# A change to a kernel

A Trainium2 kernel in raw Bass. Each change is traced through the code before it is run; then its result is given, and at the end why.

## The inputs

From the reference program:

~~~python
D_MODEL = 1024
BATCH = 1
SEQ = 256
DEPTH = 2
EPS = 1e-6
D_FF = -(-8 * D_MODEL // (3 * 256)) * 256
POOL_WINDOWS = (2, 4, 8, 16)
POOL_WIDTH = D_MODEL // 2
POOL_GROUP = POOL_WIDTH // len(POOL_WINDOWS)
HGRN_HEADS = 4
HGRN_DK = 128
HGRN_DV = (D_MODEL // 2) // HGRN_HEADS
HGRN_CHUNK = 64
HGRN_KW = HGRN_HEADS * HGRN_DK
HGRN_VW = HGRN_HEADS * HGRN_DV
HYB_IN = POOL_WIDTH + 2 * HGRN_KW + 2 * HGRN_VW
HYB_OUT = POOL_WIDTH + HGRN_VW
DIL_GROUPS = ((128, 1), (512, 4), (2048, 16))
ATT_HEADS_PER_GROUP = 8
ATT_HEAD_DIM = 64
ATT_GROUP_WIDTH = ATT_HEADS_PER_GROUP * ATT_HEAD_DIM
N_ATT_HEADS = len(DIL_GROUPS) * ATT_HEADS_PER_GROUP
ATT_QKV = 3 * len(DIL_GROUPS) * ATT_GROUP_WIDTH
ATT_OUT = ATT_GROUP_WIDTH
REL_BUCKETS = 32
REL_MAX_DIST = 2048
N_HYB = (DEPTH + 1) // 2
N_ATT = DEPTH // 2
HEAD_DIM = 128
BLOCK = 128
GRID_W = 64
NEG_INF = -1e30
RET_HEADS = D_MODEL // 256
RET_DK = 128
RET_DV = 256
RET_CHUNK = 128
RET_THETA = 10000.0
SWA_KV_HEADS = 2
def setup_inputs(seed=0):
    out = dict(first_inputs(seed))
    for name, value in second_inputs(seed + 1).items():
        if name != "x":
            out[name + "_2"] = value
    return out
def setup_inputs(seed=0):
    import zlib
    import numpy as np
    out = dict(_drawn_inputs(seed))
    spreads = {}
    factors = {'ret_norm_2': 4.264,
     'swa_q_norm_2': 8.0,
     'swa_k_norm_2': 8.0,
     'swa_sink_2': 8.0,
     'ax_q_norm_2': 8.0,
     'ax_k_norm_2': 8.0}
    for name, (base, spread) in spreads.items():
        noise = np.random.default_rng([zlib.crc32(name.encode()), seed]).standard_normal(out[name].shape)
        drawn = base * np.exp(spread * noise) if base else spread * noise
        out[name] = __import__('jax').numpy.asarray(drawn.astype(out[name].dtype))
    for name, factor in factors.items():
        out[name] = (out[name] * factor).astype(out[name].dtype)
    return out
~~~

## The kernel

This version passes the check below. Parts that the changes do not touch are left out, as marked.

~~~python
from contextlib import ExitStack
import concourse.bass as bass
from concourse import mybir
F32 = mybir.dt.float32
F32R = mybir.dt.float32r
ALU = mybir.AluOpType
ACT = mybir.ActivationFunctionType
AX = mybir.AxisListType.X
P = 128
S = 256
D = 1024
KD = D // P
# ... lines 13 to 21 left out
HL = 4
NM = 8
DG, DH, DE = 3, 8, 64
DIL_SCALE = DE ** -0.5
HEAD_SCALE = P ** -0.5
VLEN_DIL, VLEN_SWA = 384, 512
PHASES = [("hyb_in", 10), ("hyb_out", 4), ("ffn0", 3 * NG1), ("qkv", 18), ("att_out", 2), ("ffn1", 3 * NG1),
          ("even_in", 18), ("even_out", 8), ("mlp0", 2 * NG2), ("odd_in", 6), ("odd_out", 4), ("mlp1", 2 * NG2)]
FIRST, _n = {}, 0
# ... lines 31 to 37 stand in the diff
    FIRST[_name] = _n
    _n += _k
LOADS = _n
HALVES = 2 * LOADS
BLOCK0 = {"hyb_in": 0, "qkv": 5, "even_in": 14, "odd_in": 23}
# ... lines 43 to 50 left out
lb_done att_zero gg_zero cols_in const_in wrow_in0 wrow_in1 grow_in sil_c ada_in0 ada_in1 ada_in2 ada_in3 ada_step ada_used gates_sum gates_ready x_in
raw_in0 raw_in1 raw_in2 raw_in3 raw_in4 raw_in5 hi_ready lo_ready pe_used y_bank
ssq_y mean_y root_y y_gated x_ready x_half ssq_x mean_x root_x xn_ready diag_ready mod_ready turned h32_ready hhi_ready hlo_ready
proj_free
gate_sum val_sum gate_ready hid_ready hhid_hi hhid_lo
msum mrelu mhid mhid_hi mhid_lo
band_in lb_step lb_act pool_d pool_dc pool_y pool_yc
# ... lines 58 to 66 left out
def program(nc, t):
    with ExitStack() as ctx:
# ... lines 69 to 72 left out
        def sb(stack, name, shape, dt=F32):
            return stack.enter_context(nc.sbuf_tensor(name, shape, dt))
        ps = ctx.enter_context(nc.psum_tensor("ps", [P, 8, 512], F32))
# ... lines 76 to 79 left out
        x = sb(ctx, "x", [P, 2, D])
        hboth = sb(ctx, "hboth", [P, 2, KD, S], F32R)
# ... lines 82 to 84 left out
        ident = sb(ctx, "ident", [P, P])
        ones = sb(ctx, "ones", [P, P])
        scol = sb(ctx, "scol", [P, 8, KD])
        shcol = sb(ctx, "shcol", [P, 8, KD])
        sc = sb(ctx, "sc", [P, KD])
        stat = sb(ctx, "stat", [P, 16])
        small = sb(ctx, "small", [P, 6, 16])
        diag = sb(ctx, "diag", [P, P])
        with ExitStack() as first:
            ada_ring = sb(first, "ada_ring", [P, 4, D])
            acc_a = sb(first, "acc_a", [P, D])
            scrow = sb(first, "scrow", [P, D])
            gg = sb(first, "gg", [P, 2, D])
            grow = sb(first, "grow", [P, D])
# ... lines 99 to 104 stand in the diff
            with ExitStack() as r:
                sb(r, "skew1", [P, 8])
                tmp1 = sb(r, "tmp1", [P, 2, 512])
                hid1 = sb(r, "hid1", [P, 2, 512])
                acc_b = sb(r, "acc_b", [P, 2 * 512])
                hidhi1 = sb(r, "hidhi1", [P, 2, 512], F32R)
                hidlo1 = sb(r, "hidlo1", [P, 2, 512], F32R)
            with ExitStack() as r:
                f1 = sb(r, "f1", [P, 12, S])
# ... lines 114 to 125 stand in the diff
                tok2 = sb(r, "tok2", [P, 2, 1536])
                dbias = sb(r, "dbias", [P, 2, DG, S])
                prob2 = sb(r, "prob2", [P, 2, 2, 9 * P])
        with ExitStack() as r:
            xn2 = sb(r, "xn2", [P, 2, D])
# ... lines 131 to 160 left out
        def flat(bank, n=2):
            return ps[:, bank:bank + n, :].rearrange("p a b -> p (a b)")
# ... lines 163 to 170 left out
        def bcast(ap, n):
            return ap.unsqueeze(1).to_broadcast([ap.shape[0], n, ap.shape[1]])
# ... lines 173 to 203 left out
        def splits_after(j, k):
            if j == 0:
                return [(k + 1) // 2] if k in (1, 3, 5) else []
            at = (3, 7) if j % 2 == 0 else (7, 7)
# ... lines 208 to 260 left out
        HYB = [("A", 0, 0), ("B", 1024, 4), ("B", 512, 0), ("A", 1536, 512), ("B", 2048, 8)]
# ... lines 262 to 269 left out
        def _(sp):
            def ring_free(at):
                if at - RAW in ADA_AT:
                    sp.wait_ge(s["ada_used"], ADA_AT.index(at - RAW) + 1)
                elif at >= RAW:
                    sp.wait_ge(s["lo_ready"], 2 * HYB_AT.index(at - RAW) + 2)
# ... lines 276 to 287 left out
            def load(n, it, src):
                ap, k = src
                if isinstance(it, int) and max(EARLY, len(HYB_AT)) <= n < FIRST["ffn0"]:
                    sp.wait_ge(s["lo_ready"], 2 * (n - EARLY) + 2)
                if isinstance(it, int) and n < RAW + len(HYB_AT):
                    ring_free(ring(n))
                else:
                    sp.wait_ge(s["lo_ready"], 2 * (n - RAW) + 2 + 12 * it)
                dst = raw[:, slot(n), :].rearrange("p (k n) -> p k n", k=k)
                sp.dma_start(dst, ap).then_inc(raw_in[slot(n)], 16)
            def proj(n, w, blocks, it=0, step=0):
                for b, (_, col0, _) in enumerate(blocks):
                    for kh in range(2):
                        load(n + 2 * b + kh, it, src_cols(w, col0 + step * it, kh))
            def swiglu(n, layer):
# ... lines 303 to 305 left out
                with sp.Fori(0, (NG1 - 1) // 2) as i:
# ... lines 307 to 311 left out
            def mlp(n, layer, iters):
                wi, wo = up2[layer], down2[layer]
                load(n, 0, src_up(wi, 0))
                with sp.Fori(0, iters) as i:
                    for j in range(3):
                        load(n + 1 + 2 * j, i, src_up(wi, (3 * i + j + 1) * GW))
                        load(n + 2 + 2 * j, i, src_down(wo, (3 * i + j) * GW))
                for g in range(3 * iters, NG2):
# ... lines 320 to 332 stand in the diff
            sp.wait_ge(ada_in[3], 16 * 5)
            swiglu(FIRST["ffn0"], 0)
            with sp.Fori(0, 2) as i:
                proj(FIRST["qkv"], t["att_w_qkv"][0], QKV_B, i, 1536)
            proj(FIRST["qkv"] + 12, t["att_w_qkv"][0], QKV_A)
# ... lines 338 to 340 left out
            proj(FIRST["even_in"], t["w_in_even_2"][0], EVEN)
# ... lines 342 to 345 left out
            proj(FIRST["odd_in"] + 1, t["w_in_odd_2"][0], ODD_Q)
# ... lines 347 to 350 left out
            for i, (tt, c) in enumerate(((0, slice(0, 512)), (0, slice(512, D)), (1, slice(0, 512)),
                                         (1, slice(512, 768)), (1, slice(768, D)))):
                sp.wait_ge(s["x_ready"], 4 * 7 + i + 1)
                sp.dma_start(t["out"][0, tt * P:(tt + 1) * P, c], x[:, tt, c]).then_inc(s["out_done"], 16)
            sp.wait_ge(s["out_done"], 16 * 5)
        @block.gpsimd
        def _(pool):
# ... lines 358 to 361 left out
            def gate_rows(j, ks):
                for k in ks:
                    ada_load(GATE_ITEMS[j] + k, t["ada_w"][j // 2, j % 2][k * P:(k + 1) * P, 2 * D:])
# ... lines 365 to 367 left out
            def bias_row(j):
                if j < 2:
                    pool.wait_ge(s["gg_zero"], 1)
                    pool.dma_start(gg[0:1, j, :], row_of(t["ada_b"][j // 2, j % 2, 2 * D:], D)[0:1, :]) \
                        .then_inc(s[f"wrow_in{j}"], 16)
                    return
                pool.dma_start(gg[:, j % 2, :], row_of(t["ada_b"][j // 2, j % 2, 2 * D:], D)) \
                    .then_inc(s[f"wrow_in{j % 2}"], 16)
            def gain_row(j):
                if j:
                    pool.wait_ge(s["gates_ready"], j)
                pool.dma_start(grow[:, :], row_of(t["norm_post"][j // 2, j % 2], D)).then_inc(s["grow_in"], 16)
            pool.memset(att1[:, :, :], 0.0).then_inc(s["att_zero"], 1)
# ... lines 381 to 387 stand in the diff
            gate_rows(1, range(4))
            gain_row(1)
            gate_rows(1, range(4, 8))
            mod_rows(2, range(16))
# ... lines 392 to 402 left out
            pool.wait_ge(s["vec_out"], 32)
# ... lines 404 to 406 left out
                src = bass.AP(t["vec_dil"].tensor, t["vec_dil"].offset + h * VLEN_DIL,
                              [[1, P], [DH * VLEN_DIL, DG], [1, S]])
# ... lines 409 to 417 left out
                src = bass.AP(t["vec_swa"].tensor, t["vec_swa"].offset + h * VLEN_SWA, [[1, P], [1, 3 * P]])
# ... lines 419 to 423 left out
        def _(act):
            A = nc.scalar
            def split(H, it=0):
                if isinstance(it, int) and H >= HALVES:
                    return
                n, h = H // 2, H % 2
                if h == 0:
                    act.wait_ge(raw_in[slot(n)], in_count(n) + 16 * it)
                if H >= 4:
                    act.wait_ge(s["pe_used"], H - 3 + 12 * it)
                A.copy(whi[:, H % 4, :], raw[:, slot(n), h * HALF:(h + 1) * HALF]).then_inc(s["hi_ready"], 1)
            def evac(b, done, kind, dst, f, tok, it=0, per=0):
                act.wait_ge(s["pe_used"], done + 12 * it)
                pair = pair_of(b)
                if kind == "B":
                    out = f[:, bass.ds(dst + per * it, 4), :].rearrange("p a (i t) -> p a i t", i=2)
                    A.copy(out, unpaired(flat(pair), 4)).then_inc(s["proj_free"], 1)
                elif kind == "A":
                    A.copy(tok[:, :, dst:dst + 512].rearrange("p a (i t) -> p a i t", i=2),
                           unpaired(flat(pair), 2)).then_inc(s["proj_free"], 1)
                else:
                    A.copy(f[:, dst[0]:dst[0] + 2, :].rearrange("p a (i t) -> p a i t", i=2),
                           unpaired(ps[:, pair, :], 2))
                    A.copy(tok[:, :, dst[1]:dst[1] + 256].rearrange("p a (i t) -> p a i t", i=2),
                           unpaired(ps[:, pair + 1, :], 2)) \
                        .then_inc(s["proj_free"], 1)
            def proj(name, blocks, f, tok, at=0, it=0, per=0, last=None):
                for b, (kind, _, dst) in enumerate(blocks):
                    for q in range(4):
                        if b == last and q == 3:
                            evac(BLOCK0[name] + at + b, 2 * FIRST[name] + 4 * (at + b + 1), kind, dst, f, tok, it, per)
                        split(2 * (FIRST[name] + 2 * (at + b)) + 4 + q, it)
                    if b != last:
                        evac(BLOCK0[name] + at + b, 2 * FIRST[name] + 4 * (at + b + 1), kind, dst, f, tok, it, per)
# ... lines 458 to 460 left out
            def rsqrt(dst, src, scale, sem_ln, n_ln, sem_r):
                A.activation(dst, src, ACT.Ln, bias=eps[:, 0:1], scale=scale).then_inc(sem_ln, 1)
                act.wait_ge(sem_ln, n_ln)
                A.activation(dst, dst, ACT.Exp, scale=-0.5).then_inc(sem_r, 1)
            def tables(name):
                A.preload_act_table_set(name)
            LN_EXP, SILU = "natural_log_exp_and_others", "silu_and_others"
            eps = small[:, 5, 0:1]
            small_n = [0]
            def square_y(p, i):
                c = slice((i % 2) * 512, (i % 2 + 1) * 512)
                y_ready(act, p, i)
                A.activation(xn_of(p)[0][:, i // 2, c], ps[:, 4 + i, :], ACT.Square,
                             accum_out=stat[:, i:i + 1]).then_inc(s["ssq_y"], 1)
            def square_x(j, i):
# ... lines 476 to 479 left out
                else:
                    act.wait_ge(s["x_ready"], 4 * (j - 1) + i + 1) if j else act.wait_ge(s["x_in"], 16)
                A.activation(xn_of(j)[0][:, i // 2, c], x[:, i // 2, c], ACT.Square,
                             accum_out=stat[:, 4 + i:5 + i]).then_inc(s["ssq_x"], 1)
            def root(dst, half, total, sem_mean, n, sem_root):
                act.wait_ge(s[sem_mean], n)
                small_n[0] += 1
                A.activation(dst, half, ACT.Ln, bias=total, scale=1.0 / D).then_inc(s["act_step"], 1)
                act.wait_ge(s["act_step"], small_n[0])
                A.activation(dst, dst, ACT.Exp, scale=-0.5).then_inc(s[sem_root], 1)
            def root_y(p, tt):
                act.wait_ge(s["ssq_y"], 4 * p + 2 * tt + 2)
                root(small[:, 5, 1 + tt:2 + tt], stat[:, 2 * tt + 1:2 * tt + 2], small[:, 5, 5 + tt:6 + tt],
                     "mean_y", 2 * p + tt + 1, "root_y")
# ... lines 494 to 500 stand in the diff
                    square_y(j - 1, 1)
                    root_y(j - 1, 0)
                    square_y(j - 1, 2)
                    if j != 3:
                        square_x(j, 0)
                    square_y(j - 1, 3)
                    root_y(j - 1, 1)
                    if j == 3:
                        square_x(j, 0)
                else:
                    square_x(j, 0)
                square_x(j, 1)
                root_x(j, 0)
                square_x(j, 2)
                square_x(j, 3)
                root_x(j, 1)
            def pre(j):
                if j < 4:
                    act.wait_ge(s["mod_ready"], KD + j)
                for k in range(KD):
                    if j < 4 and k % 2:
                        act.wait_ge(s["h32_ready"], 4 * (j - 1) + k // 2 + 1)
                        A.copy(hhi[:, k, :], h32_slot(j, k)).then_inc(s["hhi_ready"], 1)
                    elif j < 4:
# ... lines 525 to 527 left out
                        A.activation(h32_slot(j, k), turned_ps(j, k), ACT.Identity, bias=shcol[:, j, k:k + 1],
                                     scale=scol[:, j, k:k + 1])
                        A.activation(hhi[:, k, :], turned_ps(j, k), ACT.Identity, bias=shcol[:, j, k:k + 1],
                                     scale=scol[:, j, k:k + 1]).then_inc(s["hhi_ready"], 1)
                    else:
                        act.wait_ge(s["turned"], 8 * j + bank_last(j, k) + 1)
                        A.activation(hhi[:, k, :], turned_ps(j, k), ACT.Copy,
                                     scale=scol[:, j, k:k + 1]).then_inc(s["hhi_ready"], 1)
                    for H in splits_after(j, k):
                        split(H)
            def swiglu(n, call):
                H0, G = 2 * n, NG1 * call
                def body(g, it=0, before=range(2), after=range(2, 6)):
# ... lines 541 to 550 left out
                    A.copy(hidhi1[:, g % 2, :], hid1[:, g % 2, :]).then_inc(s["hhid_hi"], 1)
# ... lines 552 to 564 left out
            def swiglu_summed(n):
# ... lines 566 to 569 left out
                def high(g, it=0):
# ... lines 571 to 573 left out
                    A.copy(hidhi1[:, g % 2, :], hid1[:, g % 2, :]).then_inc(s["hhid_hi"], 1)
# ... lines 575 to 602 left out
            def mlp(n, call, iters):
                H0, G = 2 * n, NG2 * call
                def body(g, it=0, splits=range(4)):
# ... lines 606 to 611 left out
                    A.activation(hid2[:, g % 3, :], tmp2[:, g % 3, :], ACT.Square).then_inc(s["mhid"], 1)
                    A.activation(hidhi2[:, g % 3, :], tmp2[:, g % 3, :], ACT.Square).then_inc(s["mhid_hi"], 1)
# ... lines 614 to 618 left out
                    body(g)
                with act.Fori(1, iters) as i:
                    for g in range(3):
                        body(g, i)
# ... lines 623 to 649 stand in the diff
                if k >= 4:
                    act.wait_ge(s["hlo_ready"], k - 3)
                A.activation(h32_slot(0, k), turned_ps(0, k), ACT.Identity, bias=shcol[:, 0, k:k + 1],
# ... lines 653 to 692 stand in the diff
                             scale=col("pool_scale", g)).then_inc(s["pool_yc"], 1)
            def level_copies(lv):
                (q4, k4), (qn, kn), _ = hgrn_level(lv)
                act.wait_ge(s["hg_prep"], 2)
# ... lines 697 to 700 left out
                A.copy(qn[:, :, 0, :], q4[:, :, 0, :])
                A.copy(kn[:, :, 1, :], k4[:, :, 1, :]).then_inc(s["hg_copied"], 1)
            def merge_blocks(lv):
# ... lines 704 to 706 left out
                scores = flat(hgrn_bank(lv)).rearrange("p (a b) -> p a b", a=8)
                for i in range(P // (2 * m)):
                    r, c = slice(2 * m * i, 2 * m * i + m), slice(2 * m * i + m, 2 * m * (i + 1))
                    ins = A.copy(att1[r, :, c], scores[r, :, c])
                ins.then_inc(s["hg_merged"], 1)
# ... lines 712 to 725 left out
            act.wait_ge(s["hg_scores"], NM + 1)
            A.copy(att1o[:, :, :].rearrange("p a b -> p (a b)"), ps[:, 2, :]).then_inc(s["hg_merged"], 1)
            act.wait_ge(s["proj_free"], 5)
            A.activation(fl[:, 2048:3072], fl[:, 2048:3072], ACT.Silu).then_inc(s["sig_ready"], 1)
# ... lines 730 to 755 left out
            def dl_exp(p, hd, tt):
                a, n, k = (0, 768, 4 * p + 2 * hd) if tt else (768, 384, 4 * p + 2 * hd + 1)
                act.wait_ge(s["dl_z"], k + 1)
                A.activation(prob2[:, p % 2, hd, a:a + n], prob2[:, p % 2, hd, a:a + n], ACT.Exp, scale=-1.0,
                             bias=small[:, 0, k:k + 1], accum_out=small[:, 1, k:k + 1]).then_inc(s["dl_e"], 1)
            def dl_copy(p, i):
                j0, j1 = dl_unit(i)
                act.wait_ge(s["dl_t"], 5 * p + i + 1)
                A.copy(pt2[:, j0 * P:j1 * P], dl_turned(p, i)).then_inc(s["dl_tc"], 1)
            def dl_hi(p):
                act.wait_ge(s["dl_y"], p + 1)
                A.copy(hhi[:, p, :], yd).then_inc(s["dl_yhi"], 1)
# ... lines 768 to 803 left out
            def sw_square(i):
                act.wait_ge(s["proj_free"], 15 + (i + 1) // 2)
# ... lines 806 to 814 left out
            def sw_khi(i):
                act.wait_ge(s["nr_done"], i + 1)
                A.copy(qkhi[:, i, :], f3l[:, SWA_CHUNKS[i]:SWA_CHUNKS[i] + 512]).then_inc(s["qkv_hi"], 1)
            def sw_exp(h):
                act.wait_ge(s["sw_z"], 2 * h + 2)
                for u in range(2):
                    p = prob3[:, h % 3, u * S:(u + 1) * S]
                    A.activation(p, p, ACT.Exp, scale=-1.0, bias=small[:, 0, 2 * h + u:2 * h + u + 1],
                                 accum_out=small[:, 1, 2 * h + u:2 * h + u + 1]).then_inc(s["sw_e"], 1)
                A.activation(small[:, 3, 2 * h:2 * h + 2], small[:, 0, 2 * h:2 * h + 2], ACT.Exp,
                             bias=sinkt[:, h:h + 1]).then_inc(s["sw_sink"], 1)
            def sw_copy(h):
# ... lines 827 to 829 left out
                A.copy(pt3[:, h % 2, :], ps[:, 2, :]).then_inc(s["sw_tc"], 1)
            def sw_yhi(i):
                act.wait_ge(s["sw_o"], 2 * i + 2)
                A.copy(yhi3[:, 2 * i:2 * i + 2, :].rearrange("p a b -> p (a b)"), ps[:, 3, :]).then_inc(s["sw_hi"], 1)
# ... lines 834 to 836 left out
            def ret_square(h):
# ... lines 838 to 840 left out
                A.activation(sq3[:, h % 2, :], ps[:, 2, :], ACT.Square).then_inc(s["rt_sq"], 1)
# ... lines 842 to 859 left out
            A.activation(lgam[:, 2, :], lgam[:, 1, :], ACT.Exp).then_inc(s["act_step"], 1)
            small_n[0] += 1
            act.wait_ge(s["act_step"], small_n[0])
            A.activation(lgam[:, 3, :], lgam[:, 2, :], ACT.Ln, bias=1.0).then_inc(s["dec_ready"], 1)
# ... lines 864 to 987 left out
            def ax_exp(h):
# ... lines 989 to 991 left out
                for u in range(2):
                    A.activation(prob3[:, h % 3, u * S:(u + 1) * S], ps[:, h % 2, u * S:(u + 1) * S], ACT.Exp,
                                 bias=small[:, 0, 2 * h + u:2 * h + u + 1],
                                 accum_out=small[:, 1, 2 * h + u:2 * h + u + 1]).then_inc(s["ax_e"], 1)
# ... lines 996 to 1073 left out
        def _(dve):
            V = nc.vector
            steps = [0]
            def link(ins):
                steps[0] += 1
                ins.then_inc(s["dve_step"], 1)
                dve.wait_ge(s["dve_step"], steps[0])
            def split(H, it=0):
                if isinstance(it, int) and H >= HALVES:
                    return
                n, h = H // 2, H % 2
                dve.wait_ge(s["hi_ready"], H + 1 + 12 * it)
                V.tensor_tensor(wlo[:, H % 4, :], raw[:, slot(n), h * HALF:(h + 1) * HALF],
                                whi[:, H % 4, :].bitcast(F32), ALU.subtract).then_inc(s["lo_ready"], 1)
# ... lines 1088 to 1090 left out
            def gate_items(j, acc, ks):
                for k in ks:
                    l = GATE_ITEMS[j] + k
                    row = ada_landed(l)
                    if k == 0 and j < 2:
                        dve.wait_ge(s[f"wrow_in{j}"], 16)
                        ins = V.scalar_tensor_tensor(out=acc[:, :], in0=row, scalar=sc[:, k:k + 1], in1=gg[:, j, :],
                                                     op0=ALU.mult, op1=ALU.add)
                    elif k == 0:
                        ins = V.tensor_scalar(acc[:, :], row, sc[:, k:k + 1], None, ALU.mult)
                    else:
                        dve.wait_ge(s["ada_step"], l)
                        ins = V.scalar_tensor_tensor(out=acc[:, :], in0=row, scalar=sc[:, k:k + 1], in1=acc[:, :],
                                                     op0=ALU.mult, op1=ALU.add)
                    ins.then_inc(s["ada_step"], 1)
# ... lines 1106 to 1109 left out
            def col_items(j, cs):
                for c in cs:
                    l = COL_ITEMS[j] + c
                    weighted_row(ada_landed(l), j, c).then_inc(s["ada_step"], 1)
                    if c == 15:
                        dve.wait_ge(s["ada_step"], l + 1)
                        V.tensor_tensor(scol[:, j, :], scol[:, j, :], col("g_pre", 8 * j, 8), ALU.mult) \
                            .then_inc(s["mod_ready"], 1)
            def first_chunk(k):
                at = ADA_AT[k]
# ... lines 1120 to 1151 left out
            def mean_x(j, tt):
                dve.wait_ge(s["ssq_x"], 4 * j + 2 * tt + 1)
                V.tensor_scalar(small[:, 5, 7 + tt:8 + tt], stat[:, 4 + 2 * tt:5 + 2 * tt], 1.0 / D, EPS, ALU.mult,
                                ALU.add).then_inc(s["mean_x"], 1)
# ... lines 1156 to 1179 left out
            def total_x(j):
# ... lines 1181 to 1183 left out
                V.tensor_tensor_reduce(out=xn_of(j)[0][:, 1, 768:D], in0=x[:, 1, 768:D], in1=x[:, 1, 768:D],
                                       scale=1.0 / D, scalar=stat[:, 8:9], op0=ALU.mult, op1=ALU.add,
                                       accum_out=small[:, 5, 8:9]).then_inc(s["mean_x"], 1)
# ... lines 1187 to 1196 left out
            def scaled_x(j):
                dve.wait_ge(s["root_x"], 2 * j + 1)
                V.tensor_scalar(xn_of(j)[0][:, 0, :], x[:, 0, :], r_x[:, 0:1], None, ALU.mult) \
                    .then_inc(s["xn_ready"], 1)
            def scaled_diag(j, tt):
                dve.wait_ge(s["root_x"], 2 * j + tt + 1)
                V.tensor_scalar(diag[:, :], ident[:, :], r_x[:, tt:tt + 1], None, ALU.mult) \
                    .then_inc(s["diag_ready"], 1)
            def scaled_x1(j):
                dve.wait_ge(s["root_x"], 2 * j + 2)
# ... lines 1207 to 1241 left out
            def pre(j):
# ... lines 1243 to 1248 left out
                if j < 4:
                    dve.wait_ge(s["mod_ready"], KD + j)
# ... lines 1251 to 1265 left out
            def proj(name, blocks, at=0, it=0):
                for b in range(len(blocks)):
                    for q in range(4):
                        split(2 * (FIRST[name] + 2 * (at + b)) + 4 + q, it)
# ... lines 1270 to 1381 left out
                    for g in range(3):
                        body(g, i)
                for g in range(3 * iters, NG2):
                    body(g, 0, SPLITS.get(g, range(4)))
# ... lines 1386 to 1414 stand in the diff
                first_low(k)
            lbt = small[:, 4, :]
            dve.wait_ge(s["lb_act"], 1)
            link(V.reciprocal(lbt[:, 0:4], stat[:, 12:16]))
            link(V.tensor_tensor(lbt[:, 4:8], stat[:, 12:16], lbt[:, 0:4], ALU.mult))
            link(V.tensor_tensor(lbt[:, 0:4], lbt[:, 4:8], lbt[:, 4:8], ALU.subtract))
            link(V.tensor_scalar(lbt[:, 0:4], lbt[:, 0:4], 0.0, None, ALU.max))
            V.tensor_scalar(lbt[:, 4:8], lbt[:, 0:4], -1.0, 1.0, ALU.mult, ALU.add).then_inc(s["lb_done"], 1)
            QG = bandqk[:, 0:1024]
# ... lines 1424 to 1437 stand in the diff
            tot = [fl[:, 1024:2048], tot2[:, :]]
            def merge(lv):
                dve.wait_ge(s["hg_scores"], lv + 1)
                if lv:
# ... lines 1442 to 1447 stand in the diff
            def level(lv):
                (q4, k4), (qn, kn), nb = hgrn_level(lv)
                m = 2 ** lv // 2
                if lv == 1:
                    dve.wait_ge(s["hg_prep"], 2)
# ... lines 1453 to 1458 left out
                V.tensor_tensor(qn[:, :, 1, :], q4[:, :, 1, :], t3[:, :, 0:1].to_broadcast([P, nb, m]), ALU.mult)
                V.tensor_tensor(kn[:, :, 0, :], k4[:, :, 0, :], t3[:, :, 1:2].to_broadcast([P, nb, m]), ALU.mult)
# ... lines 1461 to 1480 left out
            dve.wait_ge(s["sig_ready"], 4)
            for c in range(2):
# ... lines 1483 to 1487 left out
                V.tensor_tensor(yv, yv, fl[:, 2048 + 512 * c:2560 + 512 * c], ALU.mult).then_inc(s["hg_fin"], 1)
# ... lines 1489 to 1512 left out
            def dl_scores(p, hd):
# ... lines 1514 to 1518 left out
                for tt, a, n in ((1, 0, 768), (0, 768, 384)):
# ... lines 1520 to 1524 left out
                    V.tensor_tensor_reduce(out=out.rearrange("p (g s) -> p g s", g=DG), in0=src, in1=win,
                                           scale=-DIL_SCALE, scalar=3.0e38, op0=ALU.add, op1=ALU.min,
                                           accum_out=small[:, 0, k:k + 1]).then_inc(s["dl_z"], 1)
# ... lines 1528 to 1531 left out
            def dl_rcp(p):
                dve.wait_ge(s["dl_e"], 4 * p + 4)
                V.reciprocal(small[:, 2, 4 * p:4 * p + 4], small[:, 1, 4 * p:4 * p + 4]).then_inc(s["dl_r"], 1)
# ... lines 1535 to 1586 left out
            def sw_scores(h):
# ... lines 1588 to 1592 left out
                for u in range(2):
                    win = bass.AP(full.tensor, full.offset + 3 * P - 1 - u * P, [list(full.ap[0]), [-1, S]])
                    V.tensor_tensor_reduce(out=prob3[:, h % 3, u * S:(u + 1) * S], in0=ps[:, h % 2, u * S:(u + 1) * S],
                                           in1=win, scale=-1.0, scalar=nsink[:, h:h + 1], op0=ALU.add, op1=ALU.min,
                                           accum_out=small[:, 0, 2 * h + u:2 * h + u + 1]).then_inc(s["sw_z"], 1)
            def sw_divide(h):
# ... lines 1599 to 1603 left out
                for u in range(2):
                    p = prob3[:, h % 3, u * S:(u + 1) * S]
                    ins = V.tensor_scalar(p, p, small[:, 4, 2 * h + u:2 * h + u + 1], None, ALU.mult)
                ins.then_inc(s["sw_pn"], 1)
# ... lines 1608 to 1620 left out
            def ret_rope(u):
                f = f3l[:, S * u:S * (u + 1)]
                c, r = rs3[:, 0, 0:S], rs3[:, 1, 0:S]
                dve.wait_ge(s["proj_free"], 18 + u // 4)
# ... lines 1625 to 1797 left out
            def ax_divide(h):
                dve.wait_ge(s["ax_e"], 2 * h + 2)
                link(V.reciprocal(small[:, 4, 2 * h:2 * h + 2], small[:, 1, 2 * h:2 * h + 2]))
                for u in range(2):
                    p = prob3[:, h % 3, u * S:(u + 1) * S]
                    ins = V.tensor_scalar(p, p, small[:, 4, 2 * h + u:2 * h + u + 1], None, ALU.mult)
# ... lines 1804 to 1872 left out
        def _(pe):
            def mm(out, lhsT, rhs, first=True, last=True):
                return pe.matmul(out, lhsT, rhs, start=first, stop=last, skip_group_check=True)
# ... lines 1876 to 1889 left out
            def proj(name, blocks, at=0, it=0, j=None):
                for i, (kind, _, _) in enumerate(blocks):
                    b = BLOCK0[name] + at + i
                    pair = pair_of(b)
                    H0 = 2 * (FIRST[name] + 2 * (at + i))
                    if b >= 3:
                        pe.wait_ge(s["proj_free"], free_for(b) + 3 * it)
                    for h in range(4):
                        proj_half(kind, pair, H0 + h, h, it, j if i == 0 else None)
# ... lines 1899 to 1997 left out
            def turn(j, warm=0):
# ... lines 1999 to 2009 left out
                if j < 4:
                    pe.wait_ge(s["diag_ready"], j + 1)
                    for k in range(KD):
                        mm(turned_ps(j, k)[:, P:S], x[:, 1, k * P:(k + 1) * P], diag[:, :]).then_inc(s["turned"], 1)
# ... lines 2014 to 2066 left out
            def mlp(n, call, j, iters):
# ... lines 2068 to 2083 left out
                with pe.Fori(1, iters) as i:
                    for g in range(3):
                        body(g, i)
                for g in range(3 * iters, NG2):
# ... lines 2088 to 2094 stand in the diff
                for tt in range(2):
                    ts = slice(tt * P, (tt + 1) * P)
                    three(ps[:, tt, :], hhi[:, k, ts], hlo[:, k, ts], paired(wh[:, 0, :]), paired(wl[:, 0, :]),
                          k == 0, k == KD - 1)
                for ft in range(4):
                    c = slice(ft * P, (ft + 1) * P)
                    m = three(ps[:, 2 + ft // 2, (ft % 2) * S:(ft % 2 + 1) * S], wh[:, 1, c], wl[:, 1, c],
                              paired(hhi[:, k, :]), paired(hlo[:, k, :]), k == 0 and ft % 2 == 0,
                              k == KD - 1 and ft % 2 == 1)
# ... lines 2104 to 2134 stand in the diff
                           bandqk[:, (i * 4 + g) * S:(i * 4 + g + 1) * S], i == 0, i == 1)
            m.then_inc(s["pool_d"], 1)
            for h in range(2, 4):
                proj_half(HYB[2][0], pair_of(2), 4 * 2 + h, h)
            qs = f1[:, 0:4, :].rearrange("p a b -> p (a b)")
            def level_scores(lv):
                QG, KR = hgrn_factors(lv)
                bank = hgrn_bank(lv)
                if lv == 0:
                    pe.wait_ge(s["hg_prep"], 1)
                    pe.wait_ge(s["sig_ready"], 3)
                if lv == 1:
                    pe.wait_ge(s["hg_prep"], 2)
                    pe.wait_ge(s["pool_yc"], 4)
                if lv == NM - 1:
                    pe.wait_ge(s["proj_free"], 4)
                elif lv > 1:
# ... lines 2152 to 2159 left out
            for i in range(8):
                b = 3 + i // 4
                if i % 4 == 0:
                    pe.wait_ge(s["proj_free"], b - 2)
                proj_half(HYB[b][0], 2 * (b % 3), 2 * FIRST["hyb_in"] + 12 + i, i % 4)
                if i == 0:
                    pe.wait_ge(s["pool_dc"], 1)
# ... lines 2167 to 2171 left out
            pe.wait_ge(s["proj_free"], 5)
            pe.wait_ge(s["hg_step"], NM - 1)
            pe.wait_ge(s["hg_copied"], NM - 1)
# ... lines 2175 to 2211 left out
            pe.wait_ge(s["proj_free"], 12)
# ... lines 2213 to 2229 left out
            def dl_turn(p, i):
                n = 5 * p + i
                pe.wait_ge(s["dl_e"], 4 * p + (2 if i < 2 else 4))
                if n < 2:
                    pe.wait_ge(s["proj_free"], 14 if n else 10)
# ... lines 2235 to 2271 left out
            pe.wait_ge(s["proj_free"], 11)
            for q in range(4):
                proj_half("A", pair_of(13), HV + q, q)
                if q == 1:
                    pe.wait_ge(s["proj_free"], 13)
# ... lines 2277 to 2312 left out
            def even_half(b, q):
                if q == 0:
                    pe.wait_ge(s["proj_free"], free_for(14 + b))
                proj_half(EVEN[b][0], pair_of(14 + b), HE + 4 * b + q, q)
            def sw_sums(i):
# ... lines 2318 to 2322 left out
                mm(ps[:, SWA_SSQ_BANK[i], :], ones[:, :], sq3[:, i % 2, :]).then_inc(s["nr_ssq"], 1)
# ... lines 2324 to 2598 left out
def constants():
# ... lines 2600 to 2609 left out
    masks = [a == b] + [(a // (2 * m) == b // (2 * m)) & (a // m % 2 == 0) & (b // m % 2 == 1)
                        for m in (1, 2, 4, 8, 16, 32, 64)]
    out["masks"] = np.stack(masks, 1).astype(f)
    voh = np.zeros((33, 3 * VLEN_DIL + VLEN_SWA), f)
    voh[32] = NEG
# ... lines 2615 to 2652 left out
def layout(v):
# ... lines 2654 to 2666 left out
    tables = np.concatenate([np.asarray(v["rel_bias"]), np.asarray(v["t5_table_2"])], 1)
    vtab = np.concatenate([tables, np.ones((1, 32), tables.dtype)], 0)
# ... lines 2669 to 2674 left out
def kernel(**inputs):
# ... lines 2676 to 2686 left out
    t["vec_dil"] = nc.dram_tensor("vec_dil", (DG, DH, VLEN_DIL), F32).ap()
    t["vec_swa"] = nc.dram_tensor("vec_swa", (8, VLEN_SWA), F32).ap()
# ... lines 2689 to 2691 left out
~~~

## The check

Each version is built for the chip and then run in the instruction-level simulator with its race detector on. The run must end, and the outputs must be finite and agree with the reference within bounds. A version can fail by a data race, a semaphore race, a deadlock, NaN or inf, wrong values, a read of memory that it has not written, or a refusal by the build. The simulator fills memory that was never written with NaN and refuses most reads of bytes that still belong to an earlier tile.

## Change 1, to the kernel above

~~~diff
--- before.py
+++ after.py
@@ -31,7 +31,7 @@
 ADA_FIRST = 8
 ADA_AT = (0, 2, 3, 5, 6, 8, 9, 11)
 HYB_AT = (1, 4, 7, 10)
-ROW_STEP = 4
+ROW_STEP = 1
 GATE_ITEMS, COL_ITEMS = (0, 24, 48, 72), (None, 8, 32, 56)
 EARLY = 3
 for _name, _k in PHASES:
@@ -99,6 +99,7 @@
             with ExitStack() as r:
                 xn1 = sb(r, "xn1", [P, 2, D])
                 h321 = sb(r, "h321", [P, 2, 512])
+                sb(r, "past_poolw", [P, 26 * 256])
                 vtab = sb(r, "vtab", [33, 24 + 8])
                 voh = sb(r, "voh", [33, 3 * VLEN_DIL + VLEN_SWA])
                 vrow = sb(r, "vrow", [8, 3 * VLEN_DIL + VLEN_SWA])
@@ -114,12 +115,12 @@
                 tok1 = sb(r, "tok1", [P, 2, 1024])
                 bandqk = sb(r, "bandqk", [P, 2048])
                 att1 = sb(r, "att1", [P, 8, P])
+                masks = sb(r, "masks", [P, NM, P])
+                poolw = sb(r, "poolw", [P, 4, P])
                 att1o = sb(r, "att1o", [P, 4, P])
                 tot2 = sb(r, "tot2", [P, 512])
-                masks = sb(r, "masks", [P, NM, P])
                 pooled = sb(r, "pooled", [P, 4, S])
                 sq1 = sb(r, "sq1", [P, 4, S])
-                poolw = sb(r, "poolw", [P, 4, P])
                 y1 = sb(r, "y1", [P, 8, S])
             with ExitStack() as r:
                 f2 = sb(r, "f2", [P, 24, S])
@@ -320,13 +321,14 @@
                     if g + 1 < NG2:
                         load(n + 1 + 2 * g, 0, src_up(wi, (g + 1) * GW))
                     load(n + min(2 + 2 * g, 2 * NG2 - 1), 0, src_down(wo, g * GW))
-            sp.dma_start(voh[:, :], t["voh"]).then_inc(s["const_in"], 16)
             sp.dma_start(x[:, :, :], t["x"][0].rearrange("(t p) n -> p t n", p=P)).then_inc(s["x_in"], 16)
             for at in range(ADA_FIRST + len(HYB_AT)):
                 if at in ADA_AT:
                     load_mod(ADA_AT.index(at))
                 else:
                     load_both(HYB_AT.index(at))
+                if at == 2:
+                    sp.dma_start(voh[:, :], t["voh"]).then_inc(s["const_in"], 16)
             proj(FIRST["hyb_in"] + 4, t["hyb_w_in"][0], HYB[2:])
             for c in range(4):
                 load(FIRST["hyb_out"] + c, 0, src_down(t["hyb_w_out"][0], c * 2 * P))
@@ -381,7 +383,7 @@
             pool.memset(gg[:, :, :], 0.0).then_inc(s["gg_zero"], 1)
             bias_row(0)
             bias_row(1)
-            pool.wait_ge(s["ada_used"], ADA_FIRST - 1)
+            pool.wait_ge(s["ada_used"], ADA_FIRST)
             gate_rows(0, range(8))
             gain_row(0)
             mod_rows(1, range(16))
@@ -494,7 +496,7 @@
             def root_x(j, tt):
                 act.wait_ge(s["ssq_x"], 4 * j + 2 * tt + 2)
                 root(small[:, 5, 3 + tt:4 + tt], stat[:, 5 + 2 * tt:6 + 2 * tt], small[:, 5, 7 + tt:8 + tt],
-                     "mean_x", 2 * j + tt + 1, "root_x")
+                     "mean_x", 2 * (j - 1) + tt + 1, "root_x")
             def norms(j):
                 if j in (1, 2, 3, 4):
                     square_y(j - 1, 0)
@@ -623,27 +625,34 @@
                 for g in range(3 * iters, NG2):
                     body(g, 0, SPLITS.get(g, range(4)))
             act.dma_start(cols[:, :], t["cols"]).then_inc(s["cols_in"], 16)
-            act.dma_start(ident[:, :], t["ident"]).then_inc(s["const_in"], 16)
+            act.dma_start(ident[:, :], t["ident"]).then_inc(s["cols_in"], 16)
             act.dma_start(vtab[:, :], t["vtab"]).then_inc(s["const_in"], 16)
-            act.wait_ge(s["cols_in"], 16)
+            act.wait_ge(s["cols_in"], 32)
             A.activation(sc[:, :], col("c", 0, 8), ACT.Silu).then_inc(s["sil_c"], 1)
             tables(LN_EXP)
             act.wait_ge(s["one_ready"], 1)
-            norms(0)
+            act.wait_ge(s["x_in"], 16)
+            for tt in range(2):
+                r = small[:, 5, 3 + tt:4 + tt]
+                A.activation(xn1[:, tt, :], x[:, tt, :], ACT.Square, accum_out=stat[:, 4 + tt:5 + tt]) \
+                    .then_inc(s["ssq_x"], 2)
+                act.wait_ge(s["ssq_x"], 2 * tt + 2)
+                rsqrt(r, stat[:, 4 + tt:5 + tt], 1.0 / D, s["act_step"], tt + 1, s["root_x"])
+            small_n[0] += 2
             act.wait_ge(s["root_x"], 2)
-            act.wait_ge(s["ssq_x"], 4)
             A.activation(xn1[:, 1, :], x[:, 1, :], ACT.Copy, scale=small[:, 5, 4:5]).then_inc(s["diag_ready"], 1)
-            act.wait_ge(s["vec_dil_c"], 4)
-            act.dma_start(t["vec_dil"].rearrange("g h n -> h g n"),
-                          vrow[:, 0:3 * VLEN_DIL].rearrange("h (g n) -> h g n", g=3)).then_inc(s["vec_out"], 16)
-            act.dma_start(t["vec_swa"], vrow[:, 3 * VLEN_DIL:]).then_inc(s["vec_out"], 16)
+            def table_row(g):
+                act.wait_ge(s["vec_dil"], 3 + g)
+                A.activation(vrow[:, g * VLEN_DIL:(g + 1) * VLEN_DIL], ps[0:8, 4 + g % 2, 0:VLEN_DIL], ACT.Copy,
+                             scale=1.0 / DIL_SCALE).then_inc(s["vec_dil_c"], 1)
             for k in range(KD):
                 split(k)
-                if k == 3:
-                    act.wait_ge(s["vec_out"], 32)
+                if k == 5:
+                    table_row(0)
+                    table_row(1)
+                if k == 7:
                     act.dma_start(bandqk[:, :], t["band"]).then_inc(s["band_in"], 16)
                     act.dma_start(poolw[:, :, :], t["pool_w"][0].rearrange("g c d -> c g d")).then_inc(s["band_in"], 16)
-                    act.dma_start(masks[:, :, :], t["masks"]).then_inc(s["band_in"], 16)
                 if k == 0:
                     act.wait_ge(s["turned"], KD)
                 act.wait_ge(s["mod_ready"], k + 1)
@@ -653,40 +662,48 @@
                              scale=scol[:, 0, k:k + 1])
                 A.activation(hhi[:, k, :], turned_ps(0, k), ACT.Identity, bias=shcol[:, 0, k:k + 1],
                              scale=scol[:, 0, k:k + 1]).then_inc(s["hhi_ready"], 1)
+                if k == 6:
+                    table_row(2)
+                    act.wait_ge(s["vec_dil"], 3 + DG)
+                    A.copy(vrow[:, 3 * VLEN_DIL:], ps[0:8, 5, :]).then_inc(s["vec_dil_c"], 1)
+                    act.wait_ge(s["vec_dil_c"], 4)
+                    act.dma_start(t["vec_dil"].rearrange("g h n -> h g n"),
+                                  vrow[:, 0:3 * VLEN_DIL].rearrange("h (g n) -> h g n", g=3)).then_inc(s["vec_out"], 16)
+                    act.dma_start(t["vec_swa"], vrow[:, 3 * VLEN_DIL:]).then_inc(s["vec_out"], 16)
             act.wait_ge(s["lb_step"], 1)
             A.activation(stat[:, 12:16], stat[:, 8:12], ACT.Exp).then_inc(s["lb_act"], 1)
             fl = f1[:, :, :].rearrange("p a b -> p (a b)")
-            for b in range(3):
-                if b == 0:
-                    split(8)
-                    split(9)
-                    evac(0, KD, "A", HYB[0][2], f1, tok1)
-                elif b == 1:
-                    evac(1, KD, "B", HYB[1][2], f1, tok1)
-                    split(10)
-                    split(11)
-                else:
-                    proj("hyb_in", HYB[b:b + 1], f1, tok1, b)
-                if b == 1:
-                    act.wait_ge(s["proj_free"], 2)
-                    A.activation(sq1[:, :, :].rearrange("p a b -> p (a b)"), fl[:, 1024:2048], ACT.Sigmoid,
-                                 scale=-1.0).then_inc(s["sig_ready"], 1)
-                    act.wait_ge(s["sig_ready"], 1)
-                    A.activation(fl[:, 1024:2048], fl[:, 1024:2048], ACT.Sigmoid).then_inc(s["sig_ready"], 1)
-                    tables(SILU)
-                    act.wait_ge(s["pool_d"], 1)
-                    A.copy(pooled[:, :, :].rearrange("p a b -> p (a b)"), flat(6)).then_inc(s["pool_dc"], 1)
-                    act.wait_ge(s["lb_done"], 1)
-                    act.wait_ge(s["sig_ready"], 2)
-                    for h in range(HL):
-                        a = h * S
-                        A.activation(bandqk[:, 1024 + a:1024 + a + S], sq1[:, h, :], ACT.Copy,
-                                     scale=small[:, 4, 4 + h:5 + h])
-                        ins = A.activation(fl[:, 1024 + a:1024 + a + S], fl[:, 1024 + a:1024 + a + S], ACT.Identity,
-                                           bias=small[:, 4, h:h + 1], scale=small[:, 4, 4 + h:5 + h])
-                    ins.then_inc(s["hg_prep"], 1)
+            split(8)
+            split(9)
+            evac(0, KD, "A", HYB[0][2], f1, tok1)
+            act.dma_start(masks[:, :, :], t["masks"]).then_inc(s["cols_in"], 16)
+            evac(1, KD, "B", HYB[1][2], f1, tok1)
+            split(10)
+            split(11)
+            act.wait_ge(s["vec_out"], 32)
+            act.wait_ge(s["proj_free"], 2)
+            A.activation(sq1[:, :, :].rearrange("p a b -> p (a b)"), fl[:, 1024:2048], ACT.Sigmoid,
+                         scale=-1.0).then_inc(s["sig_ready"], 1)
+            split(12)
+            act.wait_ge(s["sig_ready"], 1)
+            A.activation(fl[:, 1024:2048], fl[:, 1024:2048], ACT.Sigmoid).then_inc(s["sig_ready"], 1)
+            tables(SILU)
+            split(13)
+            act.wait_ge(s["pool_d"], 1)
+            A.copy(pooled[:, :, :].rearrange("p a b -> p (a b)"), flat(6)).then_inc(s["pool_dc"], 1)
+            act.wait_ge(s["lb_done"], 1)
+            act.wait_ge(s["sig_ready"], 2)
+            for h in range(HL):
+                a = h * S
+                A.activation(bandqk[:, 1024 + a:1024 + a + S], sq1[:, h, :], ACT.Copy, scale=small[:, 4, 4 + h:5 + h])
+                ins = A.activation(fl[:, 1024 + a:1024 + a + S], fl[:, 1024 + a:1024 + a + S], ACT.Identity,
+                                   bias=small[:, 4, h:h + 1], scale=small[:, 4, 4 + h:5 + h])
+            ins.then_inc(s["hg_prep"], 1)
+            split(14)
+            evac(2, 2 * FIRST["hyb_in"] + 12, HYB[2][0], HYB[2][2], f1, tok1)
             act.wait_ge(s["proj_free"], 3)
             A.activation(fl[:, 0:1024], fl[:, 0:1024], ACT.Silu).then_inc(s["sig_ready"], 1)
+            split(15)
             act.wait_ge(s["pool_y"], 1)
             for g in range(4):
                 A.activation(y1[:, g, :], ps[:, 6 + g // 2, (g % 2) * S:(g % 2 + 1) * S], ACT.Copy,
@@ -1386,29 +1403,23 @@
             V.memset(ones[:, :], 1.0)
             V.memset(shcol[:, :, :], 0.0)
             V.memset(small[:, 5, :], EPS).then_inc(s["one_ready"], 1)
-            dve.wait_ge(s["cols_in"], 16)
+            dve.wait_ge(s["sil_c"], 1)
+            spread = h321[:, :, :].rearrange("p a b -> p (a b)").rearrange("p (k n) -> p k n", k=KD)
+            link(V.tensor_tensor(spread, bcast(ident[:, :], KD), sc[:, :].unsqueeze(2).to_broadcast([P, KD, P]),
+                                 ALU.mult))
             dve.wait_ge(s["one_ready"], 1)
             V.tensor_copy(scol[:, 4:8, :].rearrange("p a b -> p (a b)"), col("g_two", 0, 32))
             link(V.tensor_scalar(col("ax_q"), col("ax_q"), HEAD_SCALE, None, ALU.mult))
             link(V.tensor_scalar(col("swa_q"), col("swa_q"), HEAD_SCALE, None, ALU.mult))
             link(V.tensor_scalar(col("b_scale", 0, 32), col("b_scale", 0, 32), 1.0, None, ALU.add))
-            dve.wait_ge(s["sil_c"], 1)
-            dve.wait_ge(s["const_in"], 48)
-            spread = h321[:, :, :].rearrange("p a b -> p (a b)").rearrange("p (k n) -> p k n", k=KD)
-            link(V.tensor_tensor(spread, bcast(ident[:, :], KD), sc[:, :].unsqueeze(2).to_broadcast([P, KD, P]),
-                                 ALU.mult))
             V.tensor_tensor(stat[:, 8:12], col("lb", 0, 4), col("lb", 0, 4), ALU.subtract).then_inc(s["lb_step"], 1)
-            for g in range(DG):
-                dve.wait_ge(s["vec_dil"], g + 1)
-                V.tensor_scalar(vrow[:, g * VLEN_DIL:(g + 1) * VLEN_DIL], ps[0:8, g, 0:VLEN_DIL], 1.0 / DIL_SCALE,
-                                None, ALU.mult).then_inc(s["vec_dil_c"], 1)
-            dve.wait_ge(s["vec_dil"], DG + 1)
-            V.tensor_copy(vrow[:, 3 * VLEN_DIL:], ps[0:8, 3, :]).then_inc(s["vec_dil_c"], 1)
-            dve.wait_ge(s["vec_dil"], DG + 2)
-            V.tensor_copy(scrow[:, :], flat(6))
-            mean_x(0, 0)
+            for nh in range(2):
+                dve.wait_ge(s["vec_dil"], nh + 1)
+                ins = V.tensor_copy(scrow[:, nh * 512:(nh + 1) * 512], ps[:, 6 + nh, :])
+            ins.then_inc(s["dve_step"], 1)
+            steps[0] += 1
             scaled_x(0)
-            mean_x(0, 1)
+            dve.wait_ge(s["dve_step"], steps[0])
             for k in range(KD):
                 first_chunk(k)
                 split(k)
@@ -1424,14 +1435,11 @@
             fl = f1[:, :, :].rearrange("p a b -> p (a b)")
             split(8)
             split(9)
-            gate_items(0, acc_a, range(4))
-            split(10)
-            split(11)
-            gate_items(0, acc_a, range(4, 8))
-            for q in range(4):
-                split(2 * (FIRST["hyb_in"] + 4) + 4 + q)
-                if q == 1:
-                    col_items(1, range(2))
+            for k in range(6):
+                gate_items(0, acc_a, (k,))
+                split(10 + k)
+            gate_items(0, acc_a, (6, 7))
+            col_items(1, range(2))
             dve.wait_ge(s["hg_prep"], 1)
             dve.wait_ge(s["sig_ready"], 3)
             V.tensor_tensor(QG, fl[:, 0:1024], fl[:, 1024:2048], ALU.mult).then_inc(s["hg_prep"], 1)
@@ -1442,6 +1450,7 @@
                     dve.wait_ge(s["hg_masked"], lv)
                 else:
                     dve.wait_ge(s["att_zero"], 1)
+                    dve.wait_ge(s["cols_in"], 48)
                 V.copy_predicated(att1[:, :, :], bcast(masks[:, lv, :].bitcast(mybir.dt.uint32), 8),
                                   flat(hgrn_bank(lv)).rearrange("p (a b) -> p a b", a=8)) \
                     .then_inc(s["hg_masked"], 1)
@@ -2088,7 +2097,7 @@
                     body(g)
             def warm_ones(n):
                 for _ in range(n):
-                    mm(ps[:, 4, 0:P], ones[:, :], ones[:, :])
+                    mm(ps[:, 0, 0:P], ones[:, :], ones[:, :])
             def first_tile(k):
                 wh, wl = half(k, 0, 2)
                 turned_in(0, k)
@@ -2104,31 +2113,37 @@
                 m.then_inc(s["pe_used"], 1)
             pe.wait_ge(s["one_ready"], 1)
             warm_ones(12)
-            pe.wait_ge(s["const_in"], 48)
-            for g in range(DG):
-                mm(ps[0:8, g, 0:VLEN_DIL], vtab[:, 8 * g:8 * g + 8], voh[:, g * VLEN_DIL:(g + 1) * VLEN_DIL]) \
-                    .then_inc(s["vec_dil"], 1)
-            mm(ps[0:8, 3, :], vtab[:, 24:32], voh[:, 3 * VLEN_DIL:]).then_inc(s["vec_dil"], 1)
             pe.wait_ge(s["dve_step"], ROW_STEP)
             spread = h321[:, :, :].rearrange("p a b -> p (a b)")
             for nh in range(2):
-                m = mm(ps[:, 6 + nh, :], ones[:, :], spread[:, nh * 512:(nh + 1) * 512])
-            m.then_inc(s["vec_dil"], 1)
-            warm_ones(6)
+                mm(ps[:, 6 + nh, :], ones[:, :], spread[:, nh * 512:(nh + 1) * 512]).then_inc(s["vec_dil"], 1)
+            warm_ones(5)
             pe.wait_ge(s["xn_ready"], 1)
             for k in range(KD):
                 pe.transpose(turned_ps(0, k)[:, 0:P], xn1[:, 0, k * P:(k + 1) * P], ident[:, :])
+            warm_ones(3)
             pe.wait_ge(s["diag_ready"], 1)
             for k in range(KD):
                 pe.transpose(turned_ps(0, k)[:, P:S], xn1[:, 1, k * P:(k + 1) * P], ident[:, :]) \
                     .then_inc(s["turned"], 1)
-            pe.wait_ge(s["vec_dil_c"], 4)
+            warm_ones(3)
             for k in range(KD):
                 first_tile(k)
+                if k == 3:
+                    pe.wait_ge(s["const_in"], 32)
+                    for g in range(2):
+                        mm(ps[0:8, 4 + g, 0:VLEN_DIL], vtab[:, 8 * g:8 * g + 8],
+                           voh[:, g * VLEN_DIL:(g + 1) * VLEN_DIL]).then_inc(s["vec_dil"], 1)
+                elif k == 5:
+                    pe.wait_ge(s["vec_dil_c"], 2)
+                    mm(ps[0:8, 4, 0:VLEN_DIL], vtab[:, 16:24], voh[:, 2 * VLEN_DIL:3 * VLEN_DIL]) \
+                        .then_inc(s["vec_dil"], 1)
+                    mm(ps[0:8, 5, :], vtab[:, 24:32], voh[:, 3 * VLEN_DIL:]).then_inc(s["vec_dil"], 1)
+            pe.wait_ge(s["vec_dil_c"], 4)
             for h in range(2):
                 proj_half(HYB[2][0], pair_of(2), 4 * 2 + h, h)
             pe.wait_ge(s["proj_free"], 1)
-            pe.wait_ge(s["band_in"], 48)
+            pe.wait_ge(s["band_in"], 32)
             for g in range(4):
                 for i in range(2):
                     m = mm(ps[:, 6 + g // 2, (g % 2) * S:(g % 2 + 1) * S], tok1[:, i, g * P:(g + 1) * P],
~~~

### Trace

1. Hunks in order.
 - `ROW_STEP` 4→1.
 - `past_poolw` pad put before `vtab`.
 - `masks`, `poolw` moved to just after `att1`.
 - SP: `voh` load moved after `at == 2`.
 - Pool: `ada_used` wait 7→8.
 - `root_x`: `mean_x` target lowered by 2.
 - ACT start: `ident` counted on `cols_in`; own norm for j=0; `table_row` on banks 4/5; `bandqk`, `poolw` loads at k=7; `masks` on `cols_in`; splits 12 to 15 spread out.
 - DVE start: `spread` first; per-bank `scrow` copies; no table copies, no `mean_x(0, ..)`; gate items interleaved with splits 10 to 15; `merge` waits `cols_in` 48.
 - PE: warm-ups in bank 0, rows first, tables after `first_tile(3)` and `(5)`, `band_in` 32.

2. Overlay bytes. `xn1` 0–8192, `h321` –12288, pad 26*256*4 = 26624 –38912, `vtab` –39040, `voh` –45696, `vrow` –52352. Other stack: `f1` 0–12288, `tok1` –20480, `bandqk` –28672, `att1` –32768, `masks` –36864, `poolw` –38912, `att1o` –40960, `tot2` –43008, `pooled` –47104, `sq1` –51200, `y1` –59392. The pad ends exactly where `poolw` ends, so the early loads of `bandqk`, `poolw` and `masks` touch only pad bytes. The stack's maximum, 59392, is unchanged.

3. Can `att1o` to `y1` overwrite live tables? `sq1` and `pooled` are written by ACT after `act.wait_ge(s["vec_out"], 32)`, and so is `y1`. The visible DVE work on HGRN follows `hg_prep` ≥ 1, which ACT raises after that wait. `att1o` is copied by ACT later. `vec_out` 32 follows all four table matmuls, so `voh` and `vtab` are dead too. Closed for printed writers.
 `dbias` sits at 36864–43008 in the fourth stack, now over `poolw`, `att1o`, `tot2` rather than `masks` and `pooled`. Pool's wait before its load is partly left out; the queue first passes `gain_row(1)` (`gates_ready` ≥ 1) and 16 rows of `mod_rows(2)`, so the load comes late. No fault is shown.

4. Semaphore totals.
 - `cols_in`: `cols` and `ident` make 32, ACT waits for the full 32, and `masks` is issued after that to make 48. No printed wait falls on a partial sum.
 - `const_in`: `vtab` + `voh` = 32, PE waits 32.
 - `band_in`: two loads = 32, PE waits 32.
 - `masks` reader: `merge(0)` waits `cols_in` 48.
 The DMA rule in the Trainium skill's page on DMA (only a full count proves landing) is kept.

5. Does PE see `spread`? The first `link` is now `spread`, raising `dve_step` to 1; PE waits 1. DVE reads `ident` and `sc` behind `sil_c`, itself after `cols_in` 32. PE's transposes use `ident` after `xn_ready`, behind ACT's same wait through `root_x`. The three `col` links make 4, the second `scrow` copy makes 5, and `dve.wait_ge(s["dve_step"], steps[0])` waits 5 before `first_chunk`. VectorE is FIFO, so the first copy is covered.

6. Norm of j=0. Square of tile 0 adds 2 to `ssq_x`, ACT waits 2; tile 1 takes it to 4, ACT waits 4. Ln raises `act_step` to 1 then 2, matching `tt + 1`; `small_n[0] += 2` keeps later counts. `eps` is `small[:, 5, 0:1]`, set to EPS before `one_ready`. `stat[:, 4+tt]` holds a whole row's sum, scaled by 1/D: the right rsqrt. `scaled_x(0)` overwrites `xn1[:, 0, :]` after `root_x` 1, which follows that tile's Square.
 Is an increment of 2 from a compute instruction legal? The Trainium skill's overview page gives compute increments as 1, against 16 for DMA. No printed line shows the builder refusing 2, and the count 4 is what later `4 * j` targets need. This stays a small risk.
 `mean_x` lost two increments at j=0; `2 * (j - 1) + tt + 1` gives 1, 2 for j=1, matching one set of two per later j.

7. PSUM. `first_tile` fills 0–3; hence `turned_ps(0, k)` occupies 4–7. Warm-ups in bank 0 meet no reader and are ordered on PE before `first_tile(0)`. Rows go to 6 and 7; DVE copies bank 6 after `vec_dil` 1 while PE writes bank 7, a different bank. `xn_ready` comes after both copies on DVE, so transposes do not overtake them.

8. Can the table matmuls in banks 4 and 5 hit ACT reading `turned_ps`? `turned_ps` is left out; eight 256-column tiles in four banks, in order, put k=0..3 in banks 4 and 5. `first_tile(3)` uses `hhi` of k=3, the last ACT read of that tile. ACT then reads k=4..7 in banks 6 and 7. The placement fits this order, though the map itself is not visible.
 `vec_dil`: rows 1, 2; tables 3, 4; then 5, 6. `table_row(g)` waits 3, 4, 5 and the last copy 6. Banks `4 + g % 2` give 4, 5, 4, and the copy uses 5. PE waits `vec_dil_c` 2 before rewriting them and 4 before `proj_half` into pair 4.

9. Deadlock over the tables? ACT at k=5 waits for matmuls behind `first_tile(3)`, needing ACT's k=3 work, already issued, and DVE's k=3 split and low part. ACT at k=6 waits for `first_tile(5)`, needing k=5 activations, already issued. The reuse waits for `vec_dil_c` 2, from k=5. SP issues `voh` at `at == 2`, early. No cycle.

10. Splits. `split(H)` on ACT waits `pe_used` H-3: 12 needs 9 and 13 needs 10, met by halves 8 and 9 (`h in range(2)`), issued before the pool matmuls. `pool_d` needs `proj_free` 1 and `band_in` only. 14 needs 11 and `evac(2)` needs 12: halves 10 and 11, whose low parts DVE makes at k=0 and 1 of the new loop. 15 needs 12. DVE order 10..15 equals the old order; it waits `hg_prep` only after split 15, and ACT raises `hg_prep` 1 before split 14 without needing DVE past `lb_done`, issued earlier. The gate items need Pool rows, released at `ada_used` 8. `ADA_AT` has eight items, consumed in the earlier `first_chunk` loop, whose increment line is left out. SP's load n=7 waits `lo_ready` 10, that is split 9. No cycle.

11. The `h321` use: `spread` is read by PE before the transposes; ACT writes `h32_slot(0, 0)` after `turned` ≥ KD, later in PE order. Closed. `vrow` on ACT reads PSUM partitions 0–7 and scales by 1/DIL_SCALE, as DVE did; `vec_dil_c` 4 precedes its store.

12. Weighing: the riskiest new access is the table writes into banks 4/5, closed by `first_tile(3)` behind `hhi` of k=3, given the usual tile order. The increment of 2 and `dbias` over `att1o`/`tot2` remain unseen risks without a shown failure. The forecast is that the version passes.

Verdict before the run: it passes the check (chance of passing: 77 in 100).

### Result

The version passed the check. It also gave the right result on a Trainium2 chip.

## Why change 1 passed

A near version failed with a data race:

~~~text
RaceCondition: Single-core race (core 0)
READ(scrow) without proper synchronization with prior op WRITE(scrow) which is DVE instruction #10, but this READ is only synchronized with DVE instructions through #8.
Prior Instruction I-2894 : DVE TensorCopy wait:S[vec_dil]>=1 out=[dt.float32@scrow_set:[[1024, 128], [1, 512]]] in=[dt.float32@ps_set+3072:[[4096, 128], [1, 512]]] 
[cut]
~~~

From that version to this one:

~~~diff
--- before.py
+++ after.py
@@ -1416,6 +1416,9 @@
             for nh in range(2):
                 dve.wait_ge(s["vec_dil"], nh + 1)
-                V.tensor_copy(scrow[:, nh * 512:(nh + 1) * 512], ps[:, 6 + nh, :])
+                ins = V.tensor_copy(scrow[:, nh * 512:(nh + 1) * 512], ps[:, 6 + nh, :])
+            ins.then_inc(s["dve_step"], 1)
+            steps[0] += 1
             scaled_x(0)
+            dve.wait_ge(s["dve_step"], steps[0])
             for k in range(KD):
                 first_chunk(k)
~~~

The easiest place to break was the hand-over of `scrow` between two VectorE steps. The copies out of banks 6 and 7 write it. Its reader is likely `first_chunk(k)`; that body is left out and the message does not name the reading instruction.

The passing kernel had no explicit wait for `scrow` there. As printed, `mean_x(0, 0)` followed the copy on the same queue, ACT's `root` waited on `mean_x`, and `scaled_x(0)` waited on `root_x`. That round trip through ACT likely ordered the copy before the read. The change computes the first norm on ACT alone, so the round trip is gone.

The replacement is `ins.then_inc(s["dve_step"], 1)` on the second copy, `steps[0] += 1`, and `dve.wait_ge(s["dve_step"], steps[0])` before the loop. The count reaches 5: `spread`, three `col` links, then the copy.

The near version lacks exactly these lines. Its message names the bank 6 copy (`ps_set+3072`, 6 × 512), waiting on `vec_dil` at 1, as DVE instruction #10, while the read was synchronized only through #8.

The rule comes from the message, and the Trainium skill's VectorE page agrees: queue order and DRAIN do not make a same-engine read after write safe. The near version on a chip: not run.

The trace in hindsight. The forecast was right. Step 5 decided it: it counted `dve_step` to 5 and quoted the wait before `first_chunk`, though it did not see that removing `mean_x(0, ..)` made that wait necessary, and step 12 ranked another access as riskiest.

Step 10 is false twice. "`pool_d` needs `proj_free` 1 and `band_in` only": those matmuls also stand behind `vec_dil_c` 4 and halves 8 and 9 on PE. "without needing DVE past `lb_done`": ACT's `split(12)` and `split(13)` need `pe_used` 9 and 10, hence halves 8 and 9, whose low parts come from `split(8)` and `split(9)`, printed after `lb_done`. No cycle follows.

Step 8 guessed the `turned_ps` map; step 3 rested partly on left-out waits. The pass settles the increment of 2 and `dbias` for this check.

To carry over. When a change removes a cross-engine handshake, check whether it also ordered a same-engine write before its read, as `mean_x` and `root_x` likely did for `scrow`, and look for the semaphore wait that replaces it.
